# A change to a kernel

A Trainium2 kernel in raw Bass. Each change is traced through the code before it is run; then its result is given, and at the end why.

## The inputs

From the reference program:

~~~python
D_MODEL = 2048
BATCH = 1
SEQ = 256
DEPTH = 1
MLA_HEADS = 16
MLA_Q_RANK = 512
MLA_KV_RANK = 512
MLA_NOPE = 128
MLA_ROPE = 64
MLA_V = 128
MLA_QK_DIM = MLA_NOPE + MLA_ROPE
ROPE_THETA = 10000.0
FOX_HEADS = 16
FOX_HEAD_DIM = 128
FOX_FORGET_BIAS = 2.0
MLA_WIDTH = MLA_HEADS * MLA_V
FOX_WIDTH = FOX_HEADS * FOX_HEAD_DIM
MIX_WIDTH = MLA_WIDTH + FOX_WIDTH
Q_BLOCK = 128
PEER_HEADS = 8
PEER_QUERY_DIM = 256
PEER_HALF = PEER_QUERY_DIM // 2
PEER_N_KEYS = 128
PEER_N_EXPERTS = PEER_N_KEYS * PEER_N_KEYS
PEER_TOPK = 16
PEER_BLOCK = 128
NORM_EPS = 1e-6
IN_SPLIT_SIZES = (MLA_Q_RANK, MLA_KV_RANK, MLA_ROPE,
                  FOX_WIDTH, FOX_WIDTH, FOX_WIDTH, FOX_HEADS,
                  MLA_WIDTH, FOX_WIDTH)
IN_WIDTH = sum(IN_SPLIT_SIZES)
IN_SPLIT_POINTS = tuple(sum(IN_SPLIT_SIZES[:i + 1]) for i in range(len(IN_SPLIT_SIZES) - 1))
DEPTH_2 = 2
D_MIX = D_MODEL
A_HEADS = 4
A_HEAD_DIM = 128
A_QK_HALF = A_HEAD_DIM // 2
D_A = A_HEADS * A_HEAD_DIM
def setup_inputs(seed=0):
    out = dict(first_inputs(seed))
    for name, value in second_inputs(seed + 1).items():
        if name != "x":
            out[name + "_2"] = value
    return out
def setup_inputs(seed=0):
    import zlib
    import numpy as np
    out = dict(_drawn_inputs(seed))
    spreads = {}
    factors = {'mix_norm_g': 3.51,
     'b_gate': 6.904,
     'mla_q_latent_g': 7.251,
     'mla_kv_latent_g': 6.288,
     'mla_q_norm_g': 7.778,
     'mla_k_norm_g': 7.678,
     'fox_q_norm_g': 5.106,
     'fox_k_norm_g': 5.751,
     'diff_lambda_2': 6.771,
     'diff_head_gain_2': 30.409,
     'conv_b_2': 8.0,
     'conv_ln_g_2': 31.742,
     'conv_ln_b_2': 28.775}
    for name, (base, spread) in spreads.items():
        noise = np.random.default_rng([zlib.crc32(name.encode()), seed]).standard_normal(out[name].shape)
        drawn = base * np.exp(spread * noise) if base else spread * noise
        out[name] = __import__('jax').numpy.asarray(drawn.astype(out[name].dtype))
    for name, factor in factors.items():
        out[name] = (out[name] * factor).astype(out[name].dtype)
    return out
~~~

## The kernel

This version passes the check below. Parts that the changes do not touch are left out, as marked.

~~~python
import math
from contextlib import ExitStack
import numpy as np
import concourse.bass as bass
from concourse import mybir
F32 = mybir.dt.float32
U32 = mybir.dt.uint32
I32 = mybir.dt.int32
ALU = mybir.AluOpType
ACT = mybir.ActivationFunctionType
AX = mybir.AxisListType.X
P = 128
S = 256
TT = S // P
D = 2048
# ... lines 16 to 20 left out
UNIT = 2048
# ... lines 22 to 28 left out
TAPS = 31
# ... lines 30 to 38 left out
for _name, _n in COLS:
    COL[_name] = NCOLS
# ... lines 41 to 45 left out
for _name, _n in KONST:
    KOL[_name] = NKONST
    NKONST += _n
GROUPS = ["fox", "mla"] * 4
KINDS2 = ["diff", "dil", "dil"]
EMIX = [[0, 0, 4, 5, 0], [10, 6, 6, 6, 0]]
# ... lines 52 to 57 stand in the diff
BUF = []
for _n in range(2 * TT * SLOTS):
    BUF.append(min(allowed(_n), key=lambda b: max([m for m in range(_n) if BUF[m] == b], default=b - NB - 1)))
PREV = [max([m for m in range(n) if BUF[m] == BUF[n]], default=None) for n in range(2 * TT * SLOTS)]
ARRIVALS = [BUF[:n + 1].count(BUF[n]) for n in range(2 * TT * SLOTS)]
def order1():
# ... lines 64 to 73 left out
    return o + [("fin", N1 - 1, d) for d in range(4)]
def order2():
# ... lines 76 to 79 left out
    return o + [("gate", 3, q) for q in range(4)] + [("pw", 0, 0)] + [("out", 2, q) for q in range(4)] + \
        [("fin", 3, d) for d in range(4)]
# ... lines 82 to 86 left out
def width(name):
    return {"small": 1280, "r": 1024}.get(name, UNIT)
PASSES = [("a", 0), ("e", 0), ("a", 1), ("e", 1), ("b", 0, 0), ("b", 1, 0), ("b", 0, 1), ("b", 1, 1)]
CH = {}
STREAM = []
_ended = {"proj": 0, "used": 0, "bank": 0}
# ... lines 93 to 104 stand in the diff
ARRIVE = []
_sent = [0] * RING
# ... lines 107 to 113 stand in the diff
    _u += FETCHES[-1][1]
def place(p, row):
    return divmod(row + ODD[("a", 1) if p[0] == "a" else ("b", p[1], 0)], 2)
def in_pairs(units, odd):
    o = np.zeros((len(units) // 2 + 1, 2, P, UNIT), units.dtype)
    o.reshape(-1, P, UNIT)[odd:odd + len(units)] = units
    return o.transpose(0, 2, 1, 3).reshape(-1, P, 2 * UNIT)
# ... lines 121 to 128 left out
    def link(self, ins):
        self.add(ins)
        self.own()
def build(nc, a, out):
    with ExitStack() as ctx:
        def sb(name, shape, dt=F32):
            return ctx.enter_context(nc.sbuf_tensor(name, shape, dt))
        def sem(name):
            return ctx.enter_context(nc.semaphore(name))
        def v3(ap, b):
            return ap.rearrange("p (a b) -> p a b", b=b)
# ... lines 140 to 143 left out
        x_sb = sb("x_sb", [P, TT, D])
        hT = sb("hT", [P, DC, P])
        hrow = sb("hrow", [P, TT, D])
        ring = sb("ring", [P, RING, UNIT])
        rows = sb("rows", [P, NB, D])
# ... lines 149 to 155 left out
        psO = ctx.enter_context(nc.psum_tensor("psO", [P, 4, 512], F32))
# ... lines 157 to 176 left out
        msum, nmean, ssl, rsl = take(4), take(2), take(4), take(2)
        part3, shift, vart = take(2), take(2), take(6)
# ... lines 179 to 194 left out
        def wk(lo, hi):
            return work[:, lo:hi]
        q192 = v3(wk(0, 768), 192)
        q_raw, k_raw, v1 = wk(0, 512), wk(1280, 1792), wk(1792, 2304)
        rr, kr = wk(768, 1024), wk(1024, 1280)
        qT, kT1 = v3(wk(2304, 2816), P), v3(wk(2816, 3328), P)
        qrT, krT1 = v3(wk(3328, 3584), P), v3(wk(3584, 3840), P)
        S0, PT = wk(3840, 4864), wk(4864, 5888)
        mN, mT, gate = wk(5888, 6400), v3(wk(6400, 6912), P), wk(6912, 7424)
        mT_raw = wk(6400, 6912)
        cqT, ckvT = v3(wk(7424, 7936), P), v3(wk(7936, 8448), P)
# ... lines 206 to 210 left out
        S1 = wk(7424, 8448)
        u_n, glu_n = S1[:, 0:512], S1[:, 512:1024]
        convh = v3(wk(8448, 9080), P + TAPS - 1)
        cacc, csq = v3(wk(9080, 9592), P), v3(wk(3328, 3840), P)
# ... lines 215 to 220 stand in the diff
        fvc, mvc = kv[:, 2048:4096], kv[:, 6144:8192]
        mkr = v3(kv[:, 8192:9216], P)
        akc = [v3(kv[:, 3072 * l:3072 * l + 512], P) for l in range(LAYERS2)]
# ... lines 224 to 234 left out
        skT = v3(wk(3840, 5888), NK)
# ... lines 236 to 240 left out
        names = ["unit_used", "proj_ready", "bank_done", "x_in", "x_left_in", "x1_in", "in_in", "first_in", "booted", "gain_done", "gain_taken", "chunk_taken", "act_own", "dve_own", "pool_own",
                 "k_in", "h_norm", "xt_done", "xt_act", "xt_dve", "rope_arg", "rope_sin", "lam_dot", "lam_exp", "lat_scaled", "latT_done",
                 "latq_ready", "latk_ready", "f_abs", "f_log", "logf_ready", "f_done", "f_ready", "rhsF_ready", "rs_ready", "qk_ready",
                 "qkT_done", "q_turned", "rT_done", "qT_ready", "kT_ready", "s_done", "shifted", "exp_done", "p_ready", "pT_done", "PT_ready",
                 "y_done", "ysq_ready", "yss_ready", "yrs_ready", "m_ready", "mT_done", "mT_ready", "x_added", "ssx_ready",
# ... lines 246 to 252 stand in the diff
         latq_ready, latk_ready, f_abs, f_log, logf_ready, f_done, f_ready, rhsF_ready, rs_ready, qk_ready,
         qkT_done, q_turned, rT_done, qT_ready, kT_ready, s_done, shifted, exp_done, p_ready, pT_done, PT_ready,
         y_done, ysq_ready, yss_ready, yrs_ready, m_ready, mT_done, mT_ready, x_added, ssx_ready,
# ... lines 256 to 262 stand in the diff
        block = ctx.enter_context(nc.Block())
        def nk(t):
            return P * (t + 1)
# ... lines 266 to 291 left out
        def _(dve):
# ... lines 293 to 295 left out
            seen = {"xt": 0, "qkT": 0, "rT": 0, "s": 0, "exp": 0, "y": 0, "rs": 0, "bank": 0, "sc": 0}
            peer = {"n": 0, "lo": 0, "hi": 0}
            def slot():
# ... lines 299 to 305 left out
                else:
# ... lines 307 to 310 left out
                    V.scalar_tensor_tensor(out=x_sb[:, t, :], in0=row_buf(n), scalar=dots[t][:, k:k + 1], in1=x_sb[:, t, :],
# ... lines 312 to 323 left out
            def take_xT(split, how, which=range(4)):
                for r in which:
                    seen["xt"] += 1
                    if not (split and r % 2):
                        continue
                    dve.wait_ge(xt_done, seen["xt"])
# ... lines 330 to 348 left out
            def startup():
# ... lines 350 to 374 left out
                link(V.tensor_reduce(lamv[:, 0:4], v3(dprod, 64), AX, ALU.add))
# ... lines 376 to 386 left out
            def softmax_in(kind, t, i, W, u):
                seen["s"] += 1
                dve.wait_ge(s_done, seen["s"])
# ... lines 390 to 409 left out
                link(V.tensor_reduce(negm[:, 4 * u:4 * u + 4], W4, AX, ALU.max, negate=True))
# ... lines 411 to 416 left out
            def take_kT(kind, t, i, l):
                seen["qkT"] += 1
                dve.wait_ge(qkT_done, seen["qkT"])
# ... lines 420 to 422 left out
            def take_y(gate_chunk):
                seen["y"] += 1
                dve.wait_ge(exp_done, seen["exp"])
                link(V.reciprocal(linv[:, 0:4], lsum[:, 0:4]))
                dve.wait_ge(chunk_taken, gate_chunk + 1)
                dve.wait_ge(y_done, seen["y"])
# ... lines 429 to 434 left out
            def add_out(t, alpha, between=None, step=0.02):
                for d in range(4):
                    if between is not None:
                        mix(between + step * d)
                    seen["bank"] += 1
                    dve.wait_ge(bank_done, seen["bank"])
                    xv = x_sb[:, t, 512 * d:512 * (d + 1)]
                    if alpha is None:
                        V.tensor_tensor(xv, xv, psO[:, d, :], ALU.add).then_inc(x_added, 1)
                        continue
                    sum_ = msum[:, d:d + 1]
                    if t == 1:
                        link(V.tensor_tensor_reduce(out=xv, in0=xv, in1=psO[:, d, :], scale=1.0, scalar=0.0, op0=ALU.add, op1=ALU.add,
                                                    accum_out=sum_))
                        dve.sem_inc(x_added, 1)
                    else:
                        if alpha == 0.0:
                            link(V.tensor_copy(xv, psO[:, d, :]))
                        else:
                            link(V.scalar_tensor_tensor(out=xv, in0=xv, scalar=alpha, in1=psO[:, d, :], op0=ALU.mult, op1=ALU.add))
                        dve.sem_inc(x_added, 1)
                        link(V.tensor_reduce(sum_, xv, AX, ALU.add))
                    if d == 2:
# ... lines 458 to 463 stand in the diff
                turn(v3(PT[:, 0:n], P), v3(S0[:, 0:n], P))
                dve.sem_inc(PT_ready, 1)
            def layer_stats(t, r):
                nm, sh, dev, bias = nmean[:, t:t + 1], shift[:, t:t + 1], vart[:, 1:2], vart[:, 0:1]
                link(V.tensor_scalar(nm, msum[:, 3:4], part3[:, t:t + 1], -1.0 / D, ALU.add, ALU.mult))
# ... lines 469 to 479 stand in the diff
                if t == 0:
                    V.memset(vart[:, 4:5], 1.0).then_inc(booted, 1)
                    dve.wait_ge(first_in, 16)
                take_xT(split, "mix_g")
# ... lines 484 to 499 left out
                for g in range(N1):
# ... lines 501 to 513 left out
                    else:
                        mix(at_y)
                        take_y(CH["a", t, "gate", g - 1])
                        if t == 0:
                            turn(mT, v3(mN, P))
# ... lines 519 to 522 left out
                    seen["rs"] += 1
                    dve.wait_ge(rs_ready, seen["rs"])
# ... lines 525 to 554 left out
                    else:
                        seen["rT"] += 1
                        dve.wait_ge(rT_done, seen["rT"])
# ... lines 558 to 560 left out
                    seen["exp"] += 1
                    if t == 0:
# ... lines 563 to 566 left out
                        if g == 0:
                            dve.wait_ge(bgrow_in, 16)
# ... lines 569 to 572 left out
                        dve.sem_inc(gate_biased, 1)
                    mix(1.0 if t == 0 or g < N1 - 1 else 0.84)
                take_y(CH["a", t, "gate", N1 - 1])
                add_out(t, None, 0.88 if t else None, 0.04)
# ... lines 577 to 590 left out
            def experts(t, split):
# ... lines 592 to 597 left out
                take_xT(split, "ffn_g", (0, 1))
# ... lines 599 to 601 left out
                link(V.tensor_reduce(ssum[:, t:t + 1], ssx, AX, ALU.add))
                dve.sem_inc(ssum_ready, 1)
                take_xT(split, "ffn_g", (2, 3))
# ... lines 605 to 609 left out
                for d in range(4):
# ... lines 611 to 613 left out
                    own.add(V.scalar_tensor_tensor(out=hrow[:, t, w], in0=x_sb[:, t, w], scalar=rsh[:, t:t + 1],
                                                   in1=psO[:, d, :] if t else grow[:, w], op0=ALU.mult, op1=ALU.mult))
# ... lines 616 to 620 left out
                for i in range(4):
                    stage(EMIX[t][1 + i])
                    seen["sc"] += 1
                    dve.wait_ge(sc_done, seen["sc"])
                    link(V.tensor_copy(sc, v3(psO[:, i, :], NK)))
# ... lines 626 to 637 left out
                    for c, (op, amount) in enumerate(((ALU.logical_shift_right, 4), (ALU.bitwise_and, 15))):
# ... lines 639 to 642 left out
                        link(V.tensor_reduce((p0, p1)[c], v3(eq, TOPK), AX, ALU.add))
# ... lines 644 to 653 left out
            def weigh(t):
                tv = v3(gates[t], TOPK)
                dve.wait_ge(top_exp, t + 1)
                link(V.tensor_reduce(tks[:, 0:8], tv, AX, ALU.add))
# ... lines 658 to 668 left out
            def apply_ln(t):
                if t == 0:
                    dve.wait_ge(lnrow_in, 64)
                for d in range(4):
                    w = slice(512 * d, 512 * (d + 1))
                    own.add(V.scalar_tensor_tensor(out=hrow[:, 1, w], in0=x_sb[:, t, w], scalar=nmean[:, t:t + 1], in1=ln_g[:, w],
                                                   op0=ALU.add, op1=ALU.mult))
                    if t == 1 and d == 0:
                        layer_rs(1, 4)
                    own.own()
                    V.scalar_tensor_tensor(out=x_sb[:, t, w], in0=hrow[:, 1, w], scalar=rsl[:, t:t + 1], in1=ln_b[:, w],
                                           op0=ALU.mult, op1=ALU.add).then_inc(x_norm, 1)
# ... lines 681 to 700 stand in the diff
                if r == 1:
                    V.memset(convh[:, :, 0:TAPS - 1], 0.0).then_inc(conv_head, 1)
                for g, kind in enumerate(KINDS2):
                    i = max(g - 1, 0)
                    at_y, at_kT, at_s = (early[:3], (0.2, 0.6, 0.65), (0.12 * last, 0.36 * last, 0.39 * last))[g]
# ... lines 706 to 709 left out
                    if g:
# ... lines 711 to 716 left out
                        if t == 1:
                            turn(mT, v3(mN, P))
# ... lines 719 to 721 left out
                    if g == 2:
                        mix(0.24 * last)
                        if t == 1:
                            dve.wait_ge(conv_done, l + 1)
                            link(V.tensor_reduce(crs, cacc.rearrange("p c s -> p s c"), AX, ALU.add))
# ... lines 727 to 731 left out
                        if t == 1:
                            dve.wait_ge(csq_ready, r)
                            link(V.tensor_reduce(cmean, csq.rearrange("p c s -> p s c"), AX, ALU.add))
# ... lines 735 to 749 left out
                    if t == 0 and g == 1:
                        dve.wait_ge(diag_used, TAPS * (l + 1))
                        for c in range(CC):
                            own.add(V.tensor_scalar(cacc[:, c, :], psO[:, 0, P * c:P * (c + 1)], col("conv_b", l * CC + c), None, ALU.add))
# ... lines 754 to 761 left out
                    seen["exp"] += 1
                    if t == 1 and kind != "diff":
                        turn_P(t)
                    if kind == "diff":
                        mix(early[3])
                        softmax_in(kind, t, i, S1, 1)
                        seen["exp"] += 1
                        dve.wait_ge(exp_done, seen["exp"])
# ... lines 770 to 777 left out
                        if t == 0:
                            dve.sem_inc(p_ready, 1)
                        else:
# ... lines 781 to 787 stand in the diff
                if t == 1:
                    turn(mT, v3(mN, P))
                    dve.sem_inc(mT_ready, 1)
# ... lines 791 to 794 left out
                if t == 1:
                    turn(mTc, v3(mN, P))
                    dve.sem_inc(mT_ready, 1)
                if r == 1:
                    add_out(t, ALPHA, 0.92)
                    mix(1.0)
                    layer_end(l, t, r)
                elif r == 2:
                    mix(1.0)
                else:
                    add_out(t, ALPHA if l == 0 else 0.0)
                    layer_end(l, t, r)
            def layer_end(l, t, r):
                layer_stats(t, r)
                if r < 4:
                    layer_rs(t, r)
                if l == 0:
                    for d in range(4):
                        xv = x_sb[:, t, 512 * d:512 * (d + 1)]
                        V.tensor_scalar(xv, xv, nmean[:, t:t + 1], rsl[:, t:t + 1], ALU.add, ALU.mult).then_inc(xh_ready, 1)
# ... lines 815 to 818 left out
            def diff_y(l, r, gate_chunk):
                seen["y"] += 1
# ... lines 821 to 844 left out
        def _(pool):
            own = Count(pool, pool_own)
            T = nc.gpsimd.tensor_tensor
            def gather(n):
# ... lines 849 to 856 left out
                if PREV[n] is not None:
# ... lines 858 to 860 left out
            def conv(l, t, step):
# ... lines 862 to 866 left out
                if step == 0:
                    pool.wait_ge(h_in, 2 * t + l + 1)
                    head = convh[:, :, 0:TAPS - 1]
                    own.link(nc.gpsimd.tensor_copy(head, hist[l]))
# ... lines 871 to 882 left out
                pool.dma_start(dst, a[name]).then_inc(in_in, 16)
            for n in range(4 * SLOTS):
                gather(n)
# ... lines 886 to 894 stand in the diff
            sp.dma_start(x_sb[:, 0, 0:D // 2], a["x"][:, 0, 0:D // 2]).then_inc(x_left_in, 16)
            sp.dma_start(x_sb[:, 0, D // 2:D], a["x"][:, 0, D // 2:D]).then_inc(x_in, 16)
            for u, many in FETCHES:
                p, row, n, how, count = STREAM[u]
                if (p, row) == (("b", 0, 1), 0):
                    sp.wait_ge(row_used, 4 * SLOTS - 4)
                for old in range(u - RING, u - RING + many):
                    if old >= 0:
                        _, _, _, was, reached = STREAM[old]
                        sp.wait_ge({"proj": proj_ready, "used": unit_used, "bank": bank_done}[was], reached)
# ... lines 905 to 907 left out
                else:
# ... lines 909 to 912 left out
                    else:
                        sp.dma_start(ring[:, s, 0:n], src[:, UNIT * half:UNIT * half + n]).then_inc(arrived[s], 16)
                if u == 8:
                    sp.dma_start(x_sb[:, 1, :], a["x"][:, 1, :]).then_inc(x1_in, 16)
                    sp.dma_start(v3(bgrow, 512), bass.AP(tensor=a["gate_bias"].tensor, offset=1024, ap=[[0, P], [1536, 8], [1, 512]])).then_inc(bgrow_in, 16)
            for d in range(4):
                w = slice(512 * d, 512 * (d + 1))
                sp.wait_ge(x_norm, 4 + d + 1)
                sp.dma_start(out[:, 1, w], x_sb[:, 1, w]).then_inc(out_sem, 16)
            sp.wait_ge(out_sem, 16 * 4)
        @block.scalar
        def _(act):
            own = Count(act, act_own)
            A = nc.scalar.activation
            seen = {"xt": 0, "qkT": 0, "rT": 0, "shift": 0, "pT": 0, "m": 0, "pq": 0, "x": 0, "turned": 0}
            def taken(key):
                act.wait_ge(proj_ready, CH[key] + 1)
                return psP[:, CH[key] % 2, :]
            def rsqrt_(dst, src, scale, eps, bias=None):
                own.link(A(dst, src, ACT.Ln, bias=eps, scale=scale))
                return A(dst, dst, ACT.Exp, scale=-0.5, **({} if bias is None else {"bias": kc(bias)}))
            def norm_x(t):
                own.link(A(hrow[:, t, :], x_sb[:, t, :], ACT.Square, accum_out=rsx[:, t:t + 1]))
# ... lines 936 to 940 left out
                else:
                    for d in range(4):
                        w = slice(512 * d, 512 * (d + 1))
                        A(hrow[:, t, w], x_sb[:, t, w], ACT.Copy, scale=rsx[:, t:t + 1]).then_inc(h_norm, 1)
            def take_xT(split, how, which=range(4)):
                for r in which:
                    seen["xt"] += 1
                    if split and r % 2:
                        continue
                    act.wait_ge(xt_done, seen["xt"])
# ... lines 951 to 968 left out
            def exps(W, t, u):
                seen["shift"] += 1
                act.wait_ge(shifted, seen["shift"])
# ... lines 972 to 976 left out
            def take_PT(t):
                seen["pT"] += 1
                act.wait_ge(pT_done, seen["pT"])
                n = HG * nk(t)
                A(PT[:, 0:n], psX[:, :, :].rearrange("p b s -> p (b s)")[:, 0:n], ACT.Copy).then_inc(PT_ready, 1)
            def take_mT(dst, scale=None):
                seen["m"] += 1
                act.wait_ge(mT_done, seen["m"])
                (A(dst, v3(psX[:, 0, :], P), ACT.Copy) if scale is None else
                 A(dst, v3(psX[:, 0, :], P), ACT.Copy, scale=scale)).then_inc(mT_ready, 1)
            def take_qT(gain=None):
                seen["qkT"] += 1
                act.wait_ge(qkT_done, seen["qkT"])
                (A(qT, v3(psX[:, 0, :], P), ACT.Copy, scale=col(gain)) if gain else
                 A(qT, v3(psX[:, 0, :], P), ACT.Copy)).then_inc(qT_ready, 1)
            def layer1(t, split):
                if t == 0:
                    act.wait_ge(first_in, 16)
                take_xT(split, "mix_g")
# ... lines 996 to 1017 left out
                for g in range(N1):
# ... lines 1019 to 1058 left out
                    if t and g and kind == "fox":
                        take_mT(mT)
                    A(value_parts(kind, i, 0, t)[-1], taken(("a", t, "v", g)), ACT.Copy, **byk).then_inc(chunk_taken, 1)
                    if t and g and kind == "mla":
                        take_mT(mT)
                    if turned(t, g):
                        seen["turned"] += 1
                        act.wait_ge(q_turned, seen["turned"])
# ... lines 1067 to 1069 left out
                    if kind == "mla" and not turned(t, g):
                        seen["rT"] += 1
                        act.wait_ge(rT_done, seen["rT"])
# ... lines 1073 to 1076 left out
                    if t == 0:
                        act.wait_ge(gate_biased, g + 1)
# ... lines 1079 to 1087 left out
                take_mT(mT)
# ... lines 1089 to 1094 left out
            def experts(t, split):
                def square(d):
                    act.wait_ge(x_added, 4 * t + d + 1)
                    w = slice(512 * d, 512 * (d + 1))
                    own.add(A(hrow[:, t, w], x_sb[:, t, w], ACT.Square, accum_out=ssx[:, d:d + 1]))
                for d in range(3):
                    square(d)
                take_xT(split, "ffn_g", (0,))
# ... lines 1103 to 1105 left out
                take_xT(split, "ffn_g", (1, 2, 3))
# ... lines 1107 to 1122 left out
            def diagonals(l, t, k0, k1):
                if t:
                    return
                for k in range(k0, k1):
                    n = l * TAPS + k
                    if n >= 2:
                        act.wait_ge(diag_used, n - 1)
                    for c in range(CC):
                        ins = A(diag[n % 2][:, c, :], ident, ACT.Copy, scale=col("conv_w", (l * CC + c) * TAPS + k))
                    ins.then_inc(diag_ready, 1)
# ... lines 1133 to 1139 stand in the diff
                    act.dma_start(bias2[:, :, 0:P], a["bias_t"][:, :, 0:P]).then_inc(bias_in, 16)
                    act.dma_start(lnc_far, a["log_count"][:, :, 0:P]).then_inc(bias_in, 16)
                A(glu_n, taken(("b", l, t, "glu", 0)), ACT.Sigmoid).then_inc(chunk_taken, 1)
                for g, kind in enumerate(KINDS2):
# ... lines 1144 to 1164 left out
                    if g and t == 0:
                        take_mT(mT, headg[:, l:l + 1] if g == 1 else None)
# ... lines 1167 to 1201 left out
                if t == 0:
                    take_mT(mT)
                else:
                    act.wait_ge(mT_ready, 2 * N1 + 4 * (r - 1) + 3)
# ... lines 1206 to 1212 stand in the diff
                act.dma_start(dst, bass.AP(tensor=a[name].tensor, offset=at_, ap=[[0, P], [1, D]])).then_inc(lnrow_in, 16)
# ... lines 1214 to 1226 stand in the diff
            startup()
            layer1(0, True)
            experts(0, True)
# ... lines 1230 to 1237 left out
        def _(pe):
            MM = nc.tensor.matmul
            TR = nc.tensor.transpose
            n_ = {"u": 0, "xt": 0, "act": 0, "dve": 0, "q": 0, "k": 0, "shift": 0, "exp": 0, "pT": 0, "m": 0, "mT": 0, "l1": 0, "pass": 0,
                  "rhs": 0}
            def unit():
                u = n_["u"]
                n_["u"] += 1
                s, reached = ARRIVE[u]
                pe.wait_ge(arrived[s], reached)
                return ring[:, u % RING, :]
            def begin(key):
                c = CH[key]
# ... lines 1251 to 1253 left out
            def units(c, q0, q1, nu, src, wide=512, begun=False):
                for q in range(q0, q1):
                    w = v3(unit()[:, 0:4 * wide], wide)
                    for k in range(4):
                        kk = 4 * q + k
# ... lines 1259 to 1265 stand in the diff
                    for j in range(4):
                        c = 4 * r + j
                        last = TR(psX[:, r % 2, P * j:P * (j + 1)], src[:, P * c:P * (c + 1)], ident)
                    last.then_inc(xt_done, 1)
# ... lines 1270 to 1277 stand in the diff
                    if q < 2:
                        turn(q + 2)
# ... lines 1280 to 1296 stand in the diff
                    last.then_inc(bank_done, 1)
            def no_a_step():
                n_["q"] += 1
# ... lines 1300 to 1302 left out
            def no_e_step():
                n_["m"] += 1
                pe.wait_ge(m_ready, n_["m"])
                n_["mT"] += 1
            def a_step(kind):
                pe.wait_ge(mT_ready, n_["mT"])
# ... lines 1309 to 1326 left out
            def b_step(kind, t, i, l, u):
                pe.wait_ge(qT_ready, n_["q"])
                pe.wait_ge(kT_ready, n_["k"])
                if u:
                    pe.wait_ge(shifted, n_["shift"])
                X, keys = score_view(t), key_parts(kind, i, l, t)
                plain = kind != "fox" or t == 0
                if not plain:
                    n_["rhs"] += 1
                    pe.wait_ge(rhsF_ready, n_["rhs"])
                    for b in range(t + 1):
                        MM(psX[:, b, :], ones[0:16, :], rhsF[:, 512 * b:512 * (b + 1)], start=True, stop=False)
# ... lines 1339 to 1342 left out
                for j in range(HG):
                    for m, kT in enumerate(keys):
                        o = scores_of(j, m)
                        if kind == "diff":
                            h = slice(64 * u, 64 * u + 64)
                            last = MM(o, qT[h, j, :], kT[h, j, :], start=True, stop=True)
                        elif kind == "mla":
                            MM(o, qT[:, j, :], kT[:, j, :], start=(j % 2 == 0 and m == 0), stop=False)
                        else:
                            bank_ends = m == t and (j == HG - 1 or (t == 1 and j == 1))
                            last = MM(o, qT[:, j, :], kT[:, j, :], start=plain, stop=(plain or bank_ends))
                if kind == "mla":
                    for j in range(HG):
                        h = slice(64 * (j // 2), 64 * (j // 2) + 64)
                        for m, krT in enumerate(rope_parts(i, t)):
                            last = MM(scores_of(j, m), qrT[h, j % 2, :], krT[h, j % 2, :], start=False, stop=(j % 2 == 1 and m == t))
                last.then_inc(s_done, 1)
                n_["shift"] += 1
                n_["exp"] += 1
            def c_step(t, combined=None):
                if combined is None:
# ... lines 1364 to 1366 left out
                X, W = score_view(t), heads_of(S0, t)
# ... lines 1368 to 1372 left out
            def d_step(kind, t, i, l, v_chunk):
# ... lines 1374 to 1376 left out
                for j in range(HG):
                    for m, v in enumerate(vals):
                        last = MM(psX[:, 1, P * j:P * (j + 1)], PT4[:, j, P * m:P * (m + 1)], v[:, P * j:P * (j + 1)],
                                  start=(m == 0), stop=(m == t))
                last.then_inc(y_done, 1)
            def e_step():
                n_["m"] += 1
                pe.wait_ge(m_ready, n_["m"])
                pe.wait_ge(mT_ready, n_["mT"])
# ... lines 1386 to 1388 left out
                n_["mT"] += 1
# ... lines 1390 to 1395 left out
            def forget_sums(t):
# ... lines 1397 to 1400 left out
                MM(psX[:, 0, 0:16], tri, logf[:, t, :], start=True, stop=(t == 0))
                if t:
                    MM(psX[:, 0, 0:16], ones, logf[:, 0, :], start=False, stop=True)
                last = MM(psX[0:16, 0, P:2 * P], logf[:, t, :], tri, start=True, stop=(t == 0))
                if t:
                    last = MM(psX[0:16, 0, P:2 * P], logf[:, 0, :], ones, start=False, stop=True)
                last.then_inc(f_done, 1)
            def gate_begin(t, g):
# ... lines 1409 to 1414 left out
                MM(psP[:, c % 2, :], selb[:, P * m:P * (m + 1)], bgt, start=True, stop=False)
                return c
            def layer1(t, split):
# ... lines 1418 to 1421 left out
                if t == 0:
                    x_first(split, x_sb[:, 0, :], x_here, ("a", t, "cq", 0))
                else:
                    x_first(split, hrow[:, t, :], lambda r: pe.wait_ge(h_norm, 2 + r), ("a", t, "cq", 0))
                units(begin(("a", t, "ckv", 0)), 0, 4, 4, hT)
                c = begin(("a", t, "small", 0))
                w = v3(unit()[:, 0:1280], 80)
                for k in range(DC):
                    last = MM(psP[:, c % 2, 0:80], hT[:, k, :], w[:, k, :], start=(k == 0), stop=(k == DC - 1))
# ... lines 1431 to 1434 left out
                def outs(k0, k1, g):
                    pe.wait_ge(mT_ready, n_["mT"])
                    out_units(k0, k1, mT, (lambda: pe.wait_ge(sc_taken, 4 * t)) if g == 1 else None)
                for g in range(N1):
# ... lines 1439 to 1477 left out
                    else:
# ... lines 1479 to 1486 left out
                        if turned(t, g):
# ... lines 1488 to 1493 left out
                            continue
# ... lines 1495 to 1516 left out
                fin_units(mT)
                n_["pass"] += 1
            def experts(t, split):
# ... lines 1520 to 1527 left out
                def scores(i):
                    pe.wait_ge(pqT_ready, 4 * t + i + 1)
                    if i == 0:
                        pe.wait_ge(sk_in, 16 * (t + 1))
                        pe.wait_ge(x_added, 4 * (t + 1))
                        if t == 1:
                            pe.wait_ge(gain_taken, 1)
                    for j in range(4):
                        last = MM(psO[:, i, P * j:P * (j + 1)], (qT, kT1)[i % 2][:, j, :], skT[:, 4 * i + j, :], start=True, stop=True)
                    last.then_inc(sc_done, 1)
                x_first(split, x_sb[:, t, :], lambda r: pe.wait_ge(x_added, 4 * t + r + 1), ("e", t, "pq", 0),
# ... lines 1539 to 1548 left out
            def gain_over():
                for d in range(4):
                    for j in range(4):
                        last = MM(psO[:, d, P * j:P * (j + 1)], col("ffn_g", 4 * d + j).to_broadcast([P, P]), ident, start=True, stop=True)
                    last.then_inc(gain_done, 1)
            def layer2(l, t, split):
                r = 2 * t + l + 1
                before = 8 + 4 * (2 * t + l)
# ... lines 1557 to 1563 stand in the diff
                        if t == 0:
                            taps(k + 2 * (q - q0), min(k + 2 * (q - q0) + 2, TAPS))
                def taps(k0, k1):
                    for k in range(k0, k1):
# ... lines 1568 to 1572 left out
                        for m in range(CC):
                            last = MM(psO[:, 0, P * m:P * (m + 1)], diag[n % 2][:, m, :], convh[:, m, k:k + P], start=(k == 0 and m == 0),
# ... lines 1575 to 1578 left out
                def outs(k0, k1, g):
                    pe.wait_ge(mT_ready, n_["mT"])
                    if t == 0 and g == 1 and k0 == 0:
                        pe.wait_ge(conv_dve, l + 1)
# ... lines 1583 to 1588 stand in the diff
                        MM(psO[:, c // 4, P * (c % 4):P * (c % 4 + 1)], hT[:, c, :], aid, start=False, stop=False)
                e_move = no_e_step if t else e_step
                def c_move(t_, combined=None):
                    no_c_step() if t_ else c_step(t_, combined)
# ... lines 1593 to 1595 left out
                for g, kind in enumerate(KINDS2):
# ... lines 1597 to 1612 left out
                    if g == 2:
                        if t:
                            pe.wait_ge(csum_ready, 2 * l + 1)
                            MM(psX[:, 1, 0:P], ones, crs, start=True, stop=True).then_inc(cm_done, 1)
                        else:
                            pe.wait_ge(conv_dve, l + 1)
                            for m in range(CC):
                                last = MM(psX[:, 1, 0:P], ones, cacc[:, m, :], start=(m == 0), stop=(m == CC - 1))
                            last.then_inc(cm_done, 1)
                        units(c, 0, 2, 4, hT)
                        if t:
                            pe.wait_ge(csum_ready, 2 * l + 2)
                            MM(psX[:, 1, P:2 * P], ones, cmean, start=True, stop=True).then_inc(cv_done, 1)
                        else:
                            pe.wait_ge(csq_ready, r)
                            for m in range(CC):
                                last = MM(psX[:, 1, P:2 * P], ones, csq[:, m, :], start=(m == 0), stop=(m == CC - 1))
# ... lines 1630 to 1668 left out
                e_move()
                units(c, 2, 4, 4, hT)
                c = begin2("pw", 0)
                pe.wait_ge(conv_act, r)
# ... lines 1673 to 1680 stand in the diff
            experts(1, False)
            layer2(0, 0, False)
            layer2(1, 0, False)
            layer2(0, 1, True)
# ... lines 1685 to 1691 left out
def tile_k(w):
    k, n = w.shape
    o = w.reshape(k // P, P, n).transpose(1, 0, 2).reshape(P, -1)
    return np.pad(o, ((0, 0), (0, UNIT - o.shape[1])))
def stream1(i):
# ... lines 1697 to 1700 left out
    for name, g, q in order1():
# ... lines 1702 to 1705 left out
        if name in ("cq", "ckv"):
            units.append(tile_k(w[k, start[name]:start[name] + 512]))
        elif name == "small":
            units.append(tile_k(np.concatenate([w[:, 1024:1088], w[:, 7232:7248]], axis=1)))
        elif name == "gate":
            units.append(tile_k(w[k, start["gates"] + 512 * mine:start["gates"] + 512 * (mine + 1)]))
        elif name == "out":
            units.append(wo[512 * mine + P * q:512 * mine + P * (q + 1)])
        elif name == "fin":
            units.append(tile_k(wo[512 * mine:512 * (mine + 1), 512 * q:512 * (q + 1)]))
        elif kind == "fox":
            c = start["f" + name] + 512 * n
            units.append(tile_k(w[k, c:c + 512]))
        else:
            part = {"q": qu[:, heads, 0:P], "r": qu[:, heads, P:192], "k": ku[:, heads, 0:P], "v": ku[:, heads, P:256]}[name]
            units.append(tile_k(part.reshape(LAT, -1)))
# ... lines 1722 to 1724 left out
def stream2(w, wo, pw):
# ... lines 1726 to 1728 left out
    for name, g, q in order2():
        k = slice(512 * q, 512 * (q + 1))
        if name == "pw":
            units.append(tile_k(pw))
            continue
        if name == "out":
            units.append(wo[512 * g + P * q:512 * g + P * (q + 1)])
            continue
        if name == "fin":
            units.append(tile_k(wo[512 * g:512 * (g + 1), 512 * q:512 * (q + 1)]))
            continue
# ... lines 1740 to 1745 left out
        units.append(tile_k(w[k, c:c + 512]))
    return np.stack(units)
def layouts(i):
# ... lines 1749 to 1751 left out
    o["w1"] = in_pairs(stream1(i), ODD["a", 1])
    wq = i["w_peer_q"][0]
    o["wq"] = np.stack([tile_k(wq[512 * q:512 * (q + 1), 512 * c:512 * (c + 1)]) for c in range(4) for q in range(4)])
    o["w2"] = np.stack([in_pairs(stream2(i["w_in_2"][l], i["w_out_2"][l], i["conv_pw_2"][l]), ODD["b", l, 0]) for l in range(LAYERS2)])
# ... lines 1756 to 1779 left out
        np.eye(P, dtype=f), vec(i["mix_norm_g"][0]), np.ones((P, P), f), upper, np.eye(P, dtype=f) * f(ALPHA), mask,
# ... lines 1781 to 1800 left out
~~~

## The check

Each version is built for the chip and then run in the instruction-level simulator with its race detector on. The run must end, and the outputs must be finite and agree with the reference within bounds. A version can fail by a data race, a semaphore race, a deadlock, NaN or inf, wrong values, a read of memory that it has not written, or a refusal by the build. The simulator fills memory that was never written with NaN and refuses most reads of bytes that still belong to an earlier tile. The race detector takes semaphore waits and drains, with what follows from them, as order. Queue order serves between TensorE's matmuls and transposes, except in the row-tile case below; on another engine it does not order a compute instruction's write after an earlier compute instruction's read, whatever the distance. It also counts as data races, when nothing orders them, two engines on one PSUM bank and 32-partition quadrant, reads included; two matmuls from different row tiles of one tiling mode into one bank and quadrant; and two Pool instructions in which different Q7 cores both read or both write the same 16 partitions, the cores being counted from each operand's start partition. A wait on an engine's compute instruction covers its earlier compute instructions. Most reads of SBUF or PSUM bytes last written under another tensor's name are refused, padding included.

## Change 1, to the kernel above

~~~diff
--- before.py
+++ after.py
@@ -52,6 +52,8 @@
 MIX1 = [14, 28, 21, 35, 21, 34, 20, 33, 25]
 GELU1 = 4
 EARLY = 0.25
+LATE = 2
+TURN = {1: 1, 3: 2, 2: 3, 4: 4}
 MIX2 = [[20, 33, 63], [43, 32, 53]]
 def allowed(n):
     return list(range(NB - 1)) + ([NB - 1] if n >= 15 else []) + ([NB] if 24 <= n < 228 or n >= 256 else [])
@@ -93,12 +95,18 @@
 for _p in PASSES:
     _order = order1() if _p[0] == "a" else order2() if _p[0] == "b" else [("pq", i, q) for i in range(4) for q in range(4)]
     for _row, (_name, _g, _q) in enumerate(_order):
+        if _p == ("b", 1, 0) and _name == "fin" and _q >= LATE:
+            continue
         _kind = GROUPS[_g] if _p[0] == "a" else "n"
         _how = "bank" if _name == "fin" else "proj" if ends_chunk(_kind, _name, _q) else "used"
         if _how == "proj":
             CH[_p + (_name, _g)] = _ended["proj"]
         _ended[_how] += 1
         STREAM.append((_p, _row, width(_name), _how, _ended[_how]))
+    if _p == ("b", 0, 1):
+        for _d in range(LATE, 4):
+            _ended["bank"] += 1
+            STREAM.append((("b", 1, 0), len(_order) - 4 + _d, UNIT, "bank", _ended["bank"]))
 PAIRED = {("a", 1): 24, ("b", 0, 0): 8, ("b", 1, 0): 8}
 ODD = {_p: [_u for _u, _s in enumerate(STREAM) if _s[0] == _p][0] % 2 for _p in PAIRED}
 FETCHES = []
@@ -107,7 +115,7 @@
 _u = 0
 while _u < len(STREAM):
     _two = _u % 2 == 0 and _u + 1 < len(STREAM) and STREAM[_u][0] in PAIRED and STREAM[_u + 1][0] == STREAM[_u][0] \
-        and STREAM[_u][1] >= PAIRED[STREAM[_u][0]] and STREAM[_u][2] == STREAM[_u + 1][2] == UNIT
+        and STREAM[_u][1] >= PAIRED[STREAM[_u][0]] and (STREAM[_u][1] + ODD[STREAM[_u][0]]) % 2 == 0 and STREAM[_u + 1][1] == STREAM[_u][1] + 1 and STREAM[_u][2] == STREAM[_u + 1][2] == UNIT
     FETCHES.append((_u, 2 if _two else 1))
     _sent[_u % RING] += 1
     ARRIVE += [(_u % RING, 16 * _sent[_u % RING])] * FETCHES[-1][1]
@@ -215,6 +223,7 @@
         hist = [v3(wk(9592 + 120 * l, 9712 + 120 * l), TAPS - 1) for l in range(LAYERS2)]
         crs, cmean = wk(512, 640), wk(640, 768)
         mTc = qT
+        mT_late = v3(wk(768, 1280), P)
         diag = [csq, cacc]
         maskF = v3(wk(512, 1024), P)
         fkc, mkc = v3(kv[:, 0:2048], P), v3(kv[:, 4096:6144], P)
@@ -246,7 +255,7 @@
                  "ssum_ready", "rsx_ready", "grow_in", "sk_in", "pqT_done", "pqT_ready", "sc_done", "sc_taken", "top_sub",
                  "top_exp", "ids_ready", "row_used", "gelu_done", "x_final", "bias_in", "h_gated", "hT_done", "h_in", "conv_done", "conv_head", "diag_ready", "diag_used", "csum_ready", "conv_dve",
                  "cm_done", "cc_ready", "csq_ready", "cv_done", "crs_ready", "cn_ready", "conv_act", "xh_ready",
-                 "lnrow_in", "x_norm", "out0_sem", "out_sem", "bgrow_in", "gate_biased", "ln_part", "sq_done", "var_ready", "sd_ready"]
+                 "lnrow_in", "x_norm", "late_added", "out0_sem", "out_sem", "bgrow_in", "gate_biased", "ln_part", "sq_done", "var_ready", "sd_ready"]
         sems = {n: sem(n) for n in names}
         (unit_used, proj_ready, bank_done, x_in, x_left_in, x1_in, in_in, first_in, booted, gain_done, gain_taken, chunk_taken, act_own, dve_own, pool_own,
          k_in, h_norm, xt_done, xt_act, xt_dve, rope_arg, rope_sin, lam_dot, lam_exp, lat_scaled, latT_done,
@@ -256,7 +265,7 @@
          ssum_ready, rsx_ready, grow_in, sk_in, pqT_done, pqT_ready, sc_done, sc_taken, top_sub,
          top_exp, ids_ready, row_used, gelu_done, x_final, bias_in, h_gated, hT_done, h_in, conv_done, conv_head, diag_ready, diag_used, csum_ready, conv_dve,
          cm_done, cc_ready, csq_ready, cv_done, crs_ready, cn_ready, conv_act, xh_ready,
-         lnrow_in, x_norm, out0_sem, out_sem, bgrow_in, gate_biased, ln_part, sq_done, var_ready, sd_ready) = (sems[n] for n in names)
+         lnrow_in, x_norm, late_added, out0_sem, out_sem, bgrow_in, gate_biased, ln_part, sq_done, var_ready, sd_ready) = (sems[n] for n in names)
         arrived = [sem(f"unit_arrived{i}") for i in range(RING)]
         row_in = [sem(f"row_in{b}") for b in range(NB + 1)]
         N_IN = 4
@@ -458,6 +467,24 @@
                         link(V.tensor_reduce(part3[:, t:t + 1], msum[:, 0:3], AX, ALU.add))
                         link(V.tensor_scalar(shift[:, t:t + 1], part3[:, t:t + 1], -1.0 / 1536, None, ALU.mult))
                         dve.sem_inc(ln_part, 1)
+            def take_sums():
+                for d in range(4):
+                    if d < LATE:
+                        seen["bank"] += 1
+                    dve.wait_ge(bank_done, seen["bank"])
+                    V.tensor_copy(x_sb[:, 0, 512 * d:512 * (d + 1)], psO[:, d, :]).then_inc(x_added, 1)
+            def add_late():
+                for d in range(LATE, 4):
+                    seen["bank"] += 1
+                    dve.wait_ge(bank_done, seen["bank"])
+                    xv = x_sb[:, 0, 512 * d:512 * (d + 1)]
+                    V.tensor_tensor(xv, xv, psO[:, d - LATE, :], ALU.add).then_inc(late_added, 1)
+                dve.wait_ge(late_added, 4 - LATE)
+                dve.wait_ge(x_added, 16)
+                link(V.tensor_reduce(msum, v3(x_sb[:, 0, :], 512), AX, ALU.add))
+                link(V.tensor_reduce(part3[:, 0:1], msum[:, 0:3], AX, ALU.add))
+                link(V.tensor_scalar(shift[:, 0:1], part3[:, 0:1], -1.0 / 1536, None, ALU.mult))
+                dve.sem_inc(ln_part, 1)
             def turn_P(t):
                 dve.wait_ge(exp_done, seen["exp"])
                 n = HG * nk(t)
@@ -469,11 +496,11 @@
                 link(V.tensor_tensor(dev, nm, sh, ALU.subtract))
                 link(V.tensor_tensor(dev, dev, dev, ALU.mult))
                 link(V.tensor_scalar(dev, dev, -1.0, 1e-5, ALU.mult, ALU.add))
-                dve.wait_ge(sq_done, r)
+                dve.wait_ge(sq_done, TURN[r])
                 link(V.scalar_tensor_tensor(out=bias, in0=ssl[:, 0:1], scalar=1.0 / D, in1=dev, op0=ALU.mult, op1=ALU.add))
                 dve.sem_inc(var_ready, 1)
             def layer_rs(t, r):
-                dve.wait_ge(sd_ready, r)
+                dve.wait_ge(sd_ready, TURN[r])
                 link(V.reciprocal(rsl[:, t:t + 1], vart[:, 2:3]))
             def layer1(t, split):
                 stage(MIX1[0] if t else 0)
@@ -681,20 +708,21 @@
             def layer2(l, t, split):
                 r = 2 * t + l + 1
                 stage(MIX2[l][0] if t == 0 else 0)
-                early, last = (EARLY, 0.35, 0.45, 0.6) if l == 0 else (0.3, 0.83, 0.87, 0.92), (1.0, 1.1)[l]
+                early, last = (EARLY, 0.6, 0.65, 0.8) if l == 0 else (0.3, 0.83, 0.87, 0.92), (1.0, 1.1)[l]
                 if l == 0:
                     take_xT(split, "copy")
                 else:
                     take_xT(split, "ln")
                 if r == 3:
-                    add_out(0, 0.0)
-                    layer_end(1, 0, 2)
+                    take_sums()
                     link(V.tensor_scalar(x_sb[:, 1, :], x_sb[:, 1, :], ALPHA, None, ALU.mult))
                     dve.wait_ge(bias_in, 64)
                     add_mask(slice(0, P), lnc_far)
                 if r == 4:
                     link(V.scalar_tensor_tensor(out=x_sb[:, 1, :], in0=x_sb[:, 1, :], scalar=ALPHA, in1=ln_g0, op0=ALU.mult, op1=ALU.mult))
                     link(V.scalar_tensor_tensor(out=x_sb[:, 1, :], in0=ln_b0, scalar=ALPHA, in1=x_sb[:, 1, :], op0=ALU.mult, op1=ALU.add))
+                    add_late()
+                    layer_end(1, 0, 2)
                 mix(early[0])
                 dve.wait_ge(chunk_taken, CH["b", l, t, "glu", 0] + 1)
                 V.tensor_tensor(u_n, u_n, glu_n, ALU.mult).then_inc(h_gated, 1)
@@ -781,7 +809,7 @@
                             turn_P(t)
                     if g < 2:
                         mix(1.0)
-                if l == 0 and t == 1:
+                if l == 1 and t == 1:
                     apply_ln(0)
                 mix(0.64 * last)
                 take_y(CH["b", l, t, "gate", 2])
@@ -886,9 +914,8 @@
             for l in range(LAYERS2):
                 for step in range(2 * TAPS):
                     conv(l, 1, step)
-                if l == 0:
-                    pool.wait_ge(x_norm, 4)
-                    pool.dma_start(out[:, 0, :], x_sb[:, 0, :]).then_inc(out0_sem, 16)
+            pool.wait_ge(x_norm, 4)
+            pool.dma_start(out[:, 0, :], x_sb[:, 0, :]).then_inc(out0_sem, 16)
             pool.wait_ge(out0_sem, 16)
         @block.sync
         def _(sp):
@@ -1133,7 +1160,7 @@
             def layer2(l, t, split):
                 r = 2 * t + l + 1
                 take_xT(split, "copy" if l == 0 else "ln")
-                if l == 0 and t == 1:
+                if l == 1 and t == 1:
                     layer_squares(0, 2)
                 A(u_n, taken(("b", l, t, "u", 0)), ACT.Copy).then_inc(chunk_taken, 1)
                 if r == 3:
@@ -1206,7 +1233,7 @@
                 A(gate, taken(("b", l, t, "gate", 3)), ACT.Silu).then_inc(chunk_taken, 1)
                 A(q_raw, taken(("b", l, t, "pw", 0)), ACT.Copy).then_inc(chunk_taken, 1)
                 if t == 0:
-                    take_mT(mTc)
+                    take_mT(mT_late if l else mTc)
                 if r != 2:
                     layer_squares(t, r)
             def ln_row(dst, name, at_):
@@ -1214,13 +1241,16 @@
             def layer_squares(t, r):
                 junk = wk(3840, 5888)
                 own.link(A(vart[:, 3:4], kc("one"), ACT.Sqrt))
-                act.wait_ge(ln_part, r)
+                act.wait_ge(ln_part, TURN[r])
+                if r == 2:
+                    act.wait_ge(late_added, 4 - LATE)
                 own.add(A(junk[:, 0:1536], x_sb[:, t, 0:1536], ACT.Square, bias=shift[:, t:t + 1], accum_out=ssl[:, 0:1]))
                 own.own()
                 act.sem_inc(sq_done, 1)
-                act.wait_ge(x_added, 8 + 4 * r)
+                if r != 2:
+                    act.wait_ge(x_added, 8 + 4 * r)
                 own.link(A(junk[:, 1536:2048], x_sb[:, t, 1536:2048], ACT.Square, bias=shift[:, t:t + 1], accum_out=ssl[:, 1:2]))
-                act.wait_ge(var_ready, r)
+                act.wait_ge(var_ready, TURN[r])
                 A(vart[:, 2:3], ssl[:, 1:2], ACT.Sqrt, scale=1.0 / D, bias=vart[:, 0:1]).then_inc(sd_ready, 1)
             def y_count(l, t):
                 return 2 * N1 + 3 * (2 * t + l) + 1
@@ -1259,7 +1289,7 @@
                         last = MM(psP[:, c % 2, 0:wide], src[:, kk, :], w[:, k, :], start=(kk == 0 and not begun),
                                   stop=(kk == 4 * nu - 1))
                     last.then_inc(proj_ready if q == nu - 1 else unit_used, 1)
-            def x_first(split, src, ready, key, between=None):
+            def x_first(split, src, ready, key, between=None, head=None, mid=None):
                 back = []
                 def turn(r):
                     ready(r)
@@ -1270,8 +1300,12 @@
                     who = "dve" if split and r % 2 else "act"
                     n_[who] += 1
                     back.append(({"dve": xt_dve, "act": xt_act}[who], n_[who]))
+                if head is not None:
+                    head()
                 turn(0)
                 turn(1)
+                if mid is not None:
+                    mid()
                 c = begin(key)
                 for q in range(4):
                     pe.wait_ge(*back[q])
@@ -1280,17 +1314,23 @@
                     elif q == 2 and between is not None:
                         between()
                     units(c, q, q + 1, 4, hT)
-            def out_units(k0, k1, src, first, last_group=False):
+            def out_units(k0, k1, src, first, ends=4):
                 if first and k0 == 0:
                     first()
                 for k in range(k0, k1):
                     w = v3(unit(), 512)
                     for d in range(4):
-                        last = MM(psO[:, d, :], src[:, k, :], w[:, d, :], start=(bool(first) and k == 0), stop=False)
+                        last = MM(psO[:, d, :], src[:, k, :], w[:, d, :], start=(bool(first) and k == 0), stop=(k == 3 and d >= ends))
                     last.then_inc(unit_used, 1)
-            def fin_units(src):
+            def late_unit(d):
+                pe.wait_ge(x_added, 16 + d - LATE + 1)
+                w = v3(unit(), 512)
+                for k in range(4):
+                    last = MM(psO[:, d - LATE, :], mT_late[:, k, :], w[:, k, :], start=(k == 0), stop=(k == 3))
+                last.then_inc(bank_done, 1)
+            def fin_units(src, upto=4):
                 pe.wait_ge(mT_ready, n_["mT"])
-                for d in range(4):
+                for d in range(upto):
                     w = v3(unit(), 512)
                     for k in range(4):
                         last = MM(psO[:, d, :], src[:, k, :], w[:, k, :], start=False, stop=(k == 3))
@@ -1557,7 +1597,8 @@
                 if l == 0:
                     x_first(split, x_sb[:, t, :], lambda r_: pe.wait_ge(x_final, t + 1), ("b", l, t, "u", 0))
                 else:
-                    x_first(split, x_sb[:, t, :], lambda r_: pe.wait_ge(xh_ready, 4 * t + r_ + 1), ("b", l, t, "u", 0))
+                    x_first(split, x_sb[:, t, :], lambda r_: pe.wait_ge(xh_ready, 4 * t + r_ + 1), ("b", l, t, "u", 0), None,
+                            (lambda: late_unit(LATE)) if t else None, (lambda: late_unit(LATE + 1)) if t else None)
                 def conv_units(c, q0, q1, k):
                     for q in range(q0, q1):
                         units(c, q, q + 1, 4, hT)
@@ -1583,6 +1624,8 @@
                     out_units(k0, k1, mT, free_O if g == 1 else None)
                 def free_O():
                     pe.wait_ge(x_added, before)
+                    if r == 4:
+                        pe.wait_ge(late_added, 4 - LATE)
                     pe.wait_ge(sc_taken, 8)
                 def residual():
                     for c in range(DC):
@@ -1673,8 +1716,8 @@
                 units(c, 0, 1, 1, cacc)
                 outs(0, 2, 3)
                 e_move()
-                out_units(2, 4, mT, None)
-                fin_units(mTc)
+                out_units(2, 4, mT, None, LATE if r == 2 else 4)
+                fin_units(mT_late if r == 2 else mTc, LATE if r == 2 else 4)
             layer1(0, True)
             experts(0, True)
             layer1(1, False)
~~~

### Trace

1. The hunks, in order.
 - Constants: LATE=2, TURN={1:1,3:2,2:3,4:4}.
 - STREAM: rows fin 2 and 3 of pass (b,1,0) move behind pass (b,0,1). The pair test gains parity and adjacency of rows.
 - `mT_late` = work[768:1280]; new semaphore `late_added`.
 - DVE: `take_sums`, `add_late`; TURN in `layer_stats` and `layer_rs`; new mix fractions; at r=3 `add_out(0, 0.0)` and `layer_end(1, 0, 2)` give way to `take_sums()`; at r=4 `add_late()` and `layer_end(1, 0, 2)` are added; `apply_ln(0)` moves from r=3 to r=4.
 - Pool: the store of out[:,0] moves after both convs.
 - ACT: `layer_squares(0, 2)` moves to r=4; `mT_late` takes the last mT of r=2; waits use TURN.
 - PE: `head` and `mid` hooks in `x_first`, `late_unit`, `ends`, `upto`, and an extra wait in `free_O`.

2. Do the stream and the bank counts agree? `_ended["bank"]` runs 4 (a,0), 8 (a,1), 12 (b,0,0), 14 (b,1,0), 18 (b,0,1), 19 and 20 for the late units, 24 (b,1,1). PE issues `fin_units(..., 2)` at r=2, four at r=3, then `head` and `mid` before `begin(key)` at r=4, which is the same order. DVE counts 13 and 14 in `take_sums`, 15 to 18 at r=3, 19 and 20 in `add_late`, 21 to 24 at the end. They match.

3. Can a pair fetch read the wrong half? The two-unit case now needs `(row + ODD) % 2 == 0` and adjacent rows, so both halves lie in one pair of `in_pairs`. A late unit at an odd u is fetched singly through `half`. Closed.

4. Are psO banks 2 and 3 complete when copied at r=3? `out_units(2, 4, mT, None, 2)` stops banks 2 and 3 at k=3. The matmuls precede fin d=1, whose `bank_done` reaches 14, and all four copies wait for at least 13 or 14, with d=2 and d=3 waiting for 14. TensorE matmuls complete in program order, as the Trainium skill's TensorE page states. Closed.

5. May `late_unit` overwrite banks 0 and 1? It waits `x_added` at 17 and 18. The count is 16 after `take_sums`, and at r=3 `add_out` increments to 17 after reading bank 0 and 18 after bank 1. The weights come from `unit()`. `start=(k == 0)` overwrites the old sum. Then `free_O` at r=4 waits `x_added` 20 and `late_added` 2 before the bank is restarted. Closed.

6. Who owns `mT_late`? ACT writes it at r=2 and PE waits `mT_ready` in `fin_units` before r=3. The printed aliases of columns 768 to 1280 are `rr`, `kr` and part of `maskF`. Layer 2's printed lines use 512 to 768 for `crs` and `cmean`. Further views in lines 206 to 240 are left out; nothing printed collides.

7. Is `add_late` ordered after the copies on DVE? The copies carry only `x_added`, and the explicit `dve.wait_ge(x_added, 16)` follows the late adds. But `link` waits on later DVE instructions (for example the ALPHA scaling at r=3), and a wait on an engine's compute instruction covers its earlier compute instructions. Both late adds are waited through `late_added` 2 before the reduce. `msum` is [P,4], and the reduce of [P,4,512] gives four values. Closed.

8. Do the statistics counters follow the new turns? `ln_part`, `sq_done`, `var_ready` and `sd_ready` are raised for r=1, 3, 2, 4, hence values 1, 2, 3, 4, equal to TURN. ACT at r=2 waits `ln_part` 3 and `late_added` 2, which covers x_sb[:,0]. Its junk in work[3840:5888] is finished before `sd_ready` 3, which DVE awaits before the softmax of r=4. Closed.

9. Is there a cycle at r=4? PE issues late unit 2, turns 0 and 1, and late unit 3 without waiting for ACT's squares. DVE's `add_late` needs bank_done 20, ACT's squares need `ln_part` 3, and DVE's `layer_stats` needs `sq_done` 3. PE's first q chunk needs `chunk_taken` from ACT after that. It advances. Pool's store waits `x_norm` 4, raised by `apply_ln(0)` at r=4, and Pool's last conv does not need that store. No deadlock.

10. Which waits left r=3 together with `apply_ln(0)`? Its first lines are `if t == 0: dve.wait_ge(lnrow_in, 64)`. `ln_row` is a DMA on the ACT queue with `.then_inc(lnrow_in, 16)`, so 64 stands for four rows. The code names four row buffers: `ln_g0`, `ln_b0`, `ln_g`, `ln_b`. Who reads `ln_g0` and `ln_b0`? The block `if r == 4:` does, with `in1=ln_g0` and `in0=ln_b0`.

11. Before the change DVE met `lnrow_in` 64 inside `apply_ln(0)` at r=3, ahead of r=4. Now `apply_ln(0)` sits behind `if l == 1 and t == 1:`, near `mix(0.64 * last)` of r=4, after the `r == 4` block. The printed path of DVE to that block is `take_xT(split, "ln")`, then the `scalar_tensor_tensor` with `ln_g0`. Does another wait stand in? At r=3 `dve.wait_ge(bias_in, 64)` concerns `bias2`, `lnc_far` and other loads on another semaphore. By the Trainium skill's DMA page, only the full semaphore count says the data landed; the row DMAs count on `lnrow_in`, so the `bias_in` wait, which counts other loads issued before them, does not order them, and neither do ACT's later compute increments, since ACT does not wait for the row DMAs. No other wait on `lnrow_in` is printed; the calls of `ln_row` and the body of `take_xT` are left out, and the "ln" form had no need of this wait before. The DMA write of `ln_g0` and `ln_b0` and the DVE reads at r=4 are thus unordered, even if the bytes have in fact long landed.

12. `apply_ln(0)` itself still waits before reading `ln_g` and `ln_b`, and its use of hrow[:,1] precedes `apply_ln(1)` with `own.own()` between. No second fault appears there.

13. The new banks, counters and units close. The lost `lnrow_in` wait in front of the r=4 residual scaling does not, and it is missing on every schedule. The forecast is a data race between the row loads and the DVE reads of `ln_g0` and `ln_b0`; the remaining doubt is a wait hidden in unprinted lines.

Verdict before the run: it fails with a data race (chance of passing: 14 in 100).

### Result

The version failed with a data race.

~~~text
RaceCondition: Single-core race (core 0)
READ(rows) without proper synchronization with prior op WRITE(rows) that updates lnrow_in to 48, but this READ only waited on lnrow_in >= 0. The prior op is SDMA packets on HWDGE queue of Activation (qActDynamicHW) engines 0,1,2,3,4,5,6,7,8,9,10,11,12,13,14,15 (#10 on engine 0).
Prior Instruction I-9291 : ACT DMACopy out=[dt.float32@rows_set+4096:[[12288, 128], [1, 2048]]] in=[dt.float32@in_ln_g_set:[[0, 128], [1, 2048]]] queue=qActDynamicHW mode=Copy oob_is_err=True cce_op=AluOpType.bypass single_packet=False ant_dge_precooked=True  update:S[lnrow_in]+=16
Current Instruction I-4073 : DVE TensorScalarPtr out=[dt.float32@x_sb_set+2048:[[4096, 128], [1, 2048]]] in=[dt.float32@x_sb_set+2048:[[4096, 128], [1, 2048]], 1.4142135623730951, dt.float32@rows_set+4096:[[12288, 128], [1, 2048]]] op0=AluOpType.mult reverse0=False op1=AluOpType.mult reverse1=False apply_transpose=False is_tensor_scalar_addr=False is_scalar_tensor_tensor=True is_tensor_tensor_scan=False negate_second_output=False  update:S[dve_own]++1
~~~

## Trying a fix

Step 11 found this fault. I-4073 is the first `scalar_tensor_tensor` under `if r == 4:`; its `in1=ln_g0` lies in `rows`, and it waited on `lnrow_in` for 0, while I-9291, a row load on the ACT queue, raises it to 48. The block needs the wait for 64 before its reads.

~~~diff
--- before.py
+++ after.py
@@ -720,4 +720,5 @@
                     add_mask(slice(0, P), lnc_far)
                 if r == 4:
+                    dve.wait_ge(lnrow_in, 64)
                     link(V.scalar_tensor_tensor(out=x_sb[:, 1, :], in0=x_sb[:, 1, :], scalar=ALPHA, in1=ln_g0, op0=ALU.mult, op1=ALU.mult))
                     link(V.scalar_tensor_tensor(out=x_sb[:, 1, :], in0=ln_b0, scalar=ALPHA, in1=x_sb[:, 1, :], op0=ALU.mult, op1=ALU.add))
~~~

The wait for 64 takes all four row loads before either `ln_g0` or `ln_b0` is read, and the later wait in `apply_ln(0)` stays harmless. A deadlock is unlikely, since the loads were awaited at r=3 before the change. The risk is a second fault that the first one hid: the columns of `mT_late` against left-out views, the late sums, or the order of the moved squares on ACT. Chance of passing: 77 in 100.

The patched version passed the check.

The run confirms that the added wait orders the row loads before both r=4 reads under this schedule, with no deadlock and no second fault behind it; the patched version was not run on a chip. It cures the fault and keeps the whole change. The block now also waits for the `ln_g` and `ln_b` rows, which share the semaphore, and the wait inside `apply_ln(0)` is left redundant. No other printed place needs mending.

## Why change 1 failed

The deciding rule, from the Trainium skill's DMA page, is that completion is not FIFO per issuing engine and only the full semaphore count shows that data has landed. Before the change, the `dve.wait_ge(lnrow_in, 64)` inside `apply_ln(0)` at r=3 protected both r=4 reads, although they did not name it. A chip has no other printed order here and could read stale rows; how likely the loads are to be that late is not run.

The trace in hindsight. Steps 10 and 11 decided it, by following the wait inside the moved call. The recounts of steps 2, 5 and 8 hold: banks 4, 8, 12, 14, 18, 20, 24; `x_added` 17 and 18 for the late units and 20 in `free_O`; TURN values 1, 2, 3, 4. Step 11 left open a hidden wait in the body of `take_xT`; the message settles that there was none. The patched version adds only the wait, so its pass also settles, under the check, step 6's doubt about unprinted views over `mT_late` and agrees with step 9 that there is no deadlock.

To carry over. When a change moves a call later, list the waits inside its body and check every read and write that stood between its old and its new place and that such a wait covered, here the reads of DMA-loaded rows.
